# A change to a kernel

A Trainium2 kernel in raw Bass. Each change is traced through the code before it is run; then its result is given, and at the end why.

## The inputs

From the reference program:

~~~python
D_MODEL = 1024
BATCH = 1
SEQ = 512
DEPTH = 1
GRID_W = 64
CTX_LEN = 256
MIX_WIDTH = D_MODEL
RWKV_WIDTH = MIX_WIDTH // 2
HEAD_SIZE = 64
RWKV_HEADS = RWKV_WIDTH // HEAD_SIZE
FNET_WIDTH = MIX_WIDTH - RWKV_WIDTH
FNET_GROUPS = 8
FNET_GROUP_W = FNET_WIDTH // FNET_GROUPS
DECAY_LORA = 64
ICLR_LORA = 64
GATE_LORA = 128
N_DIR = 2
SHIFT_WIDTH = 3 * RWKV_WIDTH + N_DIR * (DECAY_LORA + ICLR_LORA + GATE_LORA)
IN_WIDTH = SHIFT_WIDTH + FNET_WIDTH
N_EXPERTS = 32
TOP_K = 4
D_FF = D_MODEL
SWIGLU_LIMIT = 7.0
SWIGLU_ALPHA = 1.702
EXPERT_BLOCK = 128
DEEPNORM_ALPHA = (2.0 * DEPTH) ** 0.25
DEEPNORM_BETA = (8.0 * DEPTH) ** -0.25
LN_EPS = 1e-5
GN_EPS = 64e-5
DEPTH_2 = 2
HEAD_DIM = 64
Q_BLOCK = 128
ROPE_THETA = 10000.0
EPS = 1e-6
NSA_HEADS = 8
NSA_KV_GROUPS = 2
NSA_CMP_LEN = 32
NSA_CMP_STRIDE = 16
NSA_CMP_HIDDEN = 128
NSA_SEL_LEN = 64
NSA_SEL_TOPK = 16
NSA_WINDOW = 512
FORCE_SCORE = 1e9
NSA_WIDTH = NSA_HEADS * HEAD_DIM
NSA_KV_WIDTH = NSA_KV_GROUPS * HEAD_DIM
def setup_inputs(seed=0):
    out = dict(first_inputs(seed))
    for name, value in second_inputs(seed + 1).items():
        if name != "x":
            out[name + "_2"] = value
    return out
def setup_inputs(seed=0):
    import zlib
    import numpy as np
    out = dict(_drawn_inputs(seed))
    spreads = {}
    factors = {'c_ctx': 2.88,
     'b_ada': 3.591,
     'w2_decay': 8.0,
     'a0': 3.39,
     'a2_iclr': 3.948,
     'r_k': 7.457,
     'k_k': 5.135,
     'k_a': 5.708,
     'gn_g': 8.0,
     'gn_b': 8.0,
     'b_fno': 8.0,
     'b_router': 8.0,
     'b1': 8.0,
     'b2': 8.0,
     'norm_g_2': 3.075,
     'mem_norm_g_2': 8.0,
     'nsa_q_norm_2': 8.0,
     'nsa_k_norm_2': 8.0,
     'cmp_pe_k_2': 8.0,
     'cmp_pe_v_2': 4.24,
     'fox_q_norm_2': 8.0,
     'fox_k_norm_2': 8.0,
     'mem_q_norm_2': 8.0,
     'mem_k_norm_2': 8.0}
    for name, (base, spread) in spreads.items():
        noise = np.random.default_rng([zlib.crc32(name.encode()), seed]).standard_normal(out[name].shape)
        drawn = base * np.exp(spread * noise) if base else spread * noise
        out[name] = __import__('jax').numpy.asarray(drawn.astype(out[name].dtype))
    for name, factor in factors.items():
        out[name] = (out[name] * factor).astype(out[name].dtype)
    return out
~~~

## The kernel

This version passes the check below. Parts that the changes do not touch are left out, as marked.

~~~python
from contextlib import ExitStack, contextmanager
import numpy as np
import concourse.bass as bass
from concourse import mybir
F32 = mybir.dt.float32
F32R = mybir.dt.float32r
I32 = mybir.dt.int32
U32 = mybir.dt.uint32
ALU = mybir.AluOpType
ACT = mybir.ActivationFunctionType
AX_X = mybir.AxisListType.X
P = 128
D = 1024
KD = D // P
SEQ = 512
# ... lines 16 to 22 left out
HS = 64
SHIFT = 2048
FN = 512
E = 32
TOPK = 4
CH = 64
# ... lines 29 to 34 left out
LIMIT = 7.0
SW_ALPHA = 1.702
# ... lines 37 to 45 left out
RING = 20
LATE_SLOTS = 4
EARLY = 9
RING_AT = 229344 - RING * 8192
# ... lines 50 to 109 left out
        at, where, parts = 0, {}, []
# ... lines 111 to 127 left out
def stage(nc, *names):
    keep = ExitStack()
    sems = [keep.enter_context(nc.semaphore(f"{n}_{LEFT['turn']}")) for n in names]
    for s in LEFT["sems"]:
        nc.gpsimd.sem_clear(s)
    with nc.Block() as block:
        yield (block, *sems)
    LEFT["keep"].close()
    LEFT["keep"], LEFT["sems"], LEFT["turn"] = keep, sems, 1 - LEFT["turn"]
# ... lines 137 to 144 left out
    shape = list(ap.shape)
    shape[axis] = n
# ... lines 147 to 175 left out
def front(nc, A, ps, T, Q, ring, first_weights, H, spill):
    S = T["s"]
    nq = 4
    ada_names = [f"ada_in{i}" for i in range(len(ring))]
    with stage(nc, *ada_names, "lat_in", "ctx_in", "tab_in", "col_in", "ln_in", "c_in", "w_first", "sig_ready", "wide_ready", "prod", "part_out",
               "cols", "mapped", "sel_ready", "var_ready", "root_ready", "scaled", "turned", "turned_out", "normed", "spilled", "hi_done", "lo_done",
               "dve_step", "pool_step") as sems:
        block, ada_in = sems[0], sems[1:1 + len(ring)]
# ... lines 184 to 216 left out
        def _(act):
# ... lines 218 to 245 left out
            for v, k in jobs:
                act.activation(result(v, k, "hi"), rows_at(v, k), ACT.Identity, bias=Q["map"][:, k, v:v + 1],
                               scale=Q["map"][:, KD + k, v:v + 1]).then_inc(hi_done, 1)
# ... lines 249 to 285 left out
                dve.tensor_tensor(x[:, t, :], x[:, t, :], Q["bias"][:, :], ALU.add).then_inc(normed, 1)
# ... lines 287 to 300 left out
                dve.tensor_tensor(result(v, k, "lo"), h, result(v, k, "hi").bitcast(F32), ALU.subtract).then_inc(lo_done, 1)
# ... lines 302 to 356 left out
def project_in(nc, A, bank, T, H, ring, whi, wlo, F, rows_out, cleared):
# ... lines 358 to 360 left out
    with stage(nc, *names, "mu_in", "mu_ready", "lat", "ctx", "padded", "kept", "dve_step", "padded_used", "shift_done", "squashed", "w_hi", "w_lo",
               "wf_zeroed", "tab_in", "par_in", "mix_in") as sems:
        block, w_in = sems[0], sems[1:1 + nb]
        mu_in, mu_ready, lat, ctx, padded, kept, dve_step, padded_used, shift_done, squashed, w_hi, w_lo, wf_zeroed, tab_in, par_in, mix_in = sems[1 + nb:]
# ... lines 365 to 398 left out
        def _(pe):
            for j in range(tiles):
# ... lines 401 to 403 left out
                high, low = whi[j % 2], wlo[j // 2 % nb][:, :, (j % 2) * P:(j % 2) * P + P]
# ... lines 405 to 414 left out
        def _(act):
# ... lines 416 to 422 left out
            for j in range(tiles):
# ... lines 424 to 448 left out
                act.activation(T["mT"][:, j, SEQ:ALLT], bank[2 * (j % 2) + 1][:, 0:CTX], ACT.Copy,
                               scale=T["mu"][:, 1, j:j + 1]).then_inc(kept, 1)
# ... lines 451 to 492 left out
    for part in range(2):
# ... lines 494 to 496 left out
        mm = pe.matmul(ps[:, bank, m * 256:(m + 1) * 256], rows[:, k, m * P:(m + 1) * P], weights[:, k, :, :].rearrange("p s d -> p (s d)"),
                       start=(k == 0), stop=(k == KD - 1))
    return mm
def keep_head(sp, kvrows, made, l, c, kept):
    for part in range(2):
        sp.dma_start(kvrows[l, part].rearrange("(m p) (h d) -> p m h d", p=P, h=4)[:, :, c, :], made[:, :, part * P:(part + 1) * P]).then_inc(kept, 16)
def rwkv_prepare(nc, A, ps, T, W, c, memt, kvrows, kv1_in):
    S = T["s"]
# ... lines 505 to 508 left out
    with stage(nc, "low", "sig", "sq_in", "sumsq", "capped", "root", "inverse", "spread", "exp_in", "exps", "rk_ready", "rk_sum",
# ... lines 510 to 528 left out
        def _(pe):
            cut = slice(c * P, (c + 1) * P)
            def lower(d, i):
                lo, hi = HS * d, HS * d + HS
# ... lines 533 to 616 left out
        def _(dve):
            done = Chain(dve, dve_step)
            done(dve.tensor_scalar(W["kk"][:, :], k, par[:, 6:7], None, ALU.mult))
# ... lines 620 to 642 left out
                dve.scalar_tensor_tensor(out=W["arow"][:, d, 0:2 * TT, 1, :], in0=chunked[0], scalar=par[:, 4 + d:5 + d],
                                         in1=chunked[1], op0=ALU.mult, op1=ALU.mult).then_inc(rk_ready, 1)
            dve.wait_ge(spread, 1)
            done(dve.tensor_tensor(W["kk"][:, :], W["kk"][:, :], wide(1), ALU.mult))
            for d in range(2):
# ... lines 648 to 652 left out
                for c2 in range(2):
                    mine, place = slice(CH * c2, CH * c2 + CH), slice(CH * (1 - c2), CH * (1 - c2) + CH)
                    last = dve.scalar_tensor_tensor(out=ar[:, :, 0, place], in0=tiles(W["kk"][:, :])[:, :, mine], scalar=-1.0,
                                                    in1=tiles(W["e1"][:, d, :])[:, :, mine], op0=ALU.mult, op1=ALU.mult)
# ... lines 657 to 667 left out
        to = T["mT"][:, c + 4 * i, 0:256 * n].rearrange("p (k n) -> p k n", k=n)
# ... lines 669 to 674 left out
def rwkv_chunks(nc, A, ps, T, W, c, memt, kv0_in):
    S = T["s"]
# ... lines 677 to 683 left out
    halves = [slice(0, HS), slice(HS, P)]
# ... lines 685 to 698 left out
    with stage(nc, "eyes", "scores", "masked", "seeded", "turned", "moved", "y_begun", "x_begun", "akv", "akv_out",
# ... lines 700 to 702 left out
        y_prod, y_out, x_prod, x_out, t_prod, t_out = (by_group[i * nq:(i + 1) * nq] for i in range(6))
# ... lines 704 to 890 left out
        def _(dve):
# ... lines 892 to 916 left out
            def tail(g):
# ... lines 918 to 926 left out
                for c2 in range(2):
                    mine = slice(4 * g + c2, 4 * g + 4, 2)
# ... lines 929 to 944 left out
        at = (4 + 2 * c + q) * 512
        for half in range(2):
            sp.dma_start(W["ada"][2 * q + half], w[:, 4 * half:4 * half + 4, at:at + 512]).then_inc(ada_in, 16)
    at = (4 + 2 * c) * 512
    sp.dma_start(W["adab"][:, :], A["b_ada"][:, at:at + 1024]).then_inc(ada_in, 16)
def rwkv_close(nc, A, ps, T, W, c, memt, kvrows, kv0_in, kv1_in, ada_in, mods, mods_kept):
    S = T["s"]
    order = [[LATCH + i for i in range(NCH - LATCH)] + list(range(LATCH)),
             [NCH - 1 - i for i in range(NCH - LATCH)] + [LATCH - 1 - i for i in range(LATCH)]]
    halves = [slice(0, HS), slice(HS, P)]
    GATES, SEEN, HEADS, MODS, SUMS, TURNED = 2, 4, 6, 0, 2, 7
    with stage(nc, "zeroed", "moved0", "moved1", "state0", "state1", "seen", "based", "gates", "gate_kept", "shaped", "var_in", "root", "rw", "turned",
# ... lines 957 to 1001 left out
                pool.tensor_tensor(W["part"][0:1, q, :], W["part"][0:1, q, :], W["adab"][:, q * 512:(q + 1) * 512], ALU.add).then_inc(part_full, 1)
# ... lines 1003 to 1055 left out
        def _(act):
# ... lines 1057 to 1072 left out
            act.activation(T["mixT"][:, c, :], ps[:, TURNED, :], ACT.Copy).then_inc(mixed, 1)
            act.wait_ge(mixed, 1)
        @block.vector
        def _(dve):
# ... lines 1077 to 1085 left out
            for h in range(2):
                mine = W["yr"][:, :, :, h * HS:(h + 1) * HS].rearrange("p t d s -> p (t d) s")
# ... lines 1088 to 1102 left out
def fourier(nc, A, ps, T, B, Y, memt):
    F = T["b"]
    halves = SEQ // 2
    with stage(nc, "folded", "folded_out", "chan", "chan_out", "pos", "pos_out", "mem_in", "mg_in", "mt", "mt_out", "mean_in", "root", "memt_kept",
# ... lines 1107 to 1118 left out
        def _(dve):
# ... lines 1120 to 1129 left out
            dve.tensor_scalar(T["memrs"][:, :], T["memrs"][:, :], 1.0 / D, RMS_EPS, ALU.mult, ALU.add).then_inc(mean_in, 1)
# ... lines 1131 to 1179 left out
        def _(act):
# ... lines 1181 to 1188 left out
            for j in range(4):
                act.wait_ge(pos, j + 1)
                act.activation(B["spec"][:, j, 0:halves], ps[:, 4 + j, 0:halves], ACT.Identity, bias=B["bf"][:, j:j + 1]).then_inc(pos_out, 1)
def mix_out(nc, A, ps, T, spill, H, K, N, kvrows, mods, mods_kept):
    S = T["s"]
    with stage(nc, "w_in0", "w_in1", "w_in2", "w_in3", "x_in", "gate_in", "mod_in", "row_hi", "row_lo", "hi_done", "lo_done", "prod", "dve_step", "pool_step",
               "kv_in", "kv_mean", "kv_root") as sems:
        block, w_in, (x_in, gate_in, mod_in, row_hi, row_lo, hi_done, lo_done, prod, dve_step, pool_step, kv_in, kv_mean, kv_root) = sems[0], sems[1:5], sems[5:]
# ... lines 1197 to 1200 left out
        def _(sp):
            for q in range(4):
                n, part = q // 2, q % 2
                sp.dma_start(K["raw"][q][:, :, :], w[:, 4 * part:4 * part + 4, n * 512:(n + 1) * 512]).then_inc(w_in[q], 16)
# ... lines 1205 to 1208 left out
            sp.dma_start(N["g1"][:, :], mods[0, 0:D].partition_broadcast(P)).then_inc(gate_in, 16)
            sp.dma_start(x[:, :, :], spill[:, 0:4096].rearrange("p (t d) -> p t d", t=TT)).then_inc(x_in, 16)
            sp.dma_start(N["gain"][:, :], A["ln1_g"].partition_broadcast(P)).then_inc(mod_in, 16)
            sp.dma_start(N["bias"][:, :], A["ln1_b"].partition_broadcast(P)).then_inc(mod_in, 16)
            sp.dma_start(N["shift"][:, :], mods[0, D:2 * D].partition_broadcast(P)).then_inc(mod_in, 16)
            sp.dma_start(N["scale"][:, :], mods[0, 2 * D:3 * D].partition_broadcast(P)).then_inc(mod_in, 16)
# ... lines 1215 to 1220 left out
            done(pool.tensor_tensor(N["scale"][:, :], N["scale"][:, :], N["gain"][:, :], ALU.mult))
        @block.tensor
        def _(pe):
            pe.wait_ge(row_lo, 4)
            for q in range(4):
                n, part = q // 2, q % 2
                pe.wait_ge(lo_done, q + 1)
                for m in range(TT):
                    o, at = ps[:, 4 * n + m, :], slice(m * P, (m + 1) * P)
                    for k in range(4):
                        kk = 4 * part + k
# ... lines 1232 to 1238 left out
        def _(act):
            for j in range(4):
                act.activation(H["hi"][:, 2 * j:2 * j + 2, :], T["mixT"][:, 2 * j:2 * j + 2, :], ACT.Copy).then_inc(row_hi, 1)
            for q in range(4):
                act.wait_ge(w_in[q], 16)
                act.activation(K["hi"][q][:, :, :], K["raw"][q][:, :, :], ACT.Copy).then_inc(hi_done, 1)
# ... lines 1245 to 1247 left out
        def _(dve):
            done = Chain(dve, dve_step)
            for j in range(4):
                at = slice(2 * j, 2 * j + 2)
                dve.wait_ge(row_hi, j + 1)
                dve.tensor_tensor(H["lo"][:, at, :], T["mixT"][:, at, :], H["hi"][:, at, :].bitcast(F32), ALU.subtract).then_inc(row_lo, 1)
            for q in range(4):
                dve.wait_ge(hi_done, q + 1)
                dve.tensor_tensor(K["lo"][q][:, :, :], K["raw"][q][:, :, :], K["hi"][q][:, :, :].bitcast(F32), ALU.subtract).then_inc(lo_done, 1)
# ... lines 1257 to 1269 left out
            for n in range(2):
                cut = slice(n * 512, (n + 1) * 512)
                for m in range(TT):
                    dve.wait_ge(prod, TT * n + m + 1)
                    done(dve.tensor_tensor(N["gated"][:, m % 2, :], ps[:, 4 * n + m, :], N["g1"][:, cut], ALU.mult))
                    done(dve.scalar_tensor_tensor(out=x[:, m, cut], in0=x[:, m, cut], scalar=ALPHA, in1=N["gated"][:, m % 2, :], op0=ALU.mult, op1=ALU.add))
                    done(dve.bn_stats(six[:, m, n, :], x[:, m, cut]))
def settle(nc, A, ps, T, R, M, N, spill, rows_in, raw_in, stored, kmt):
    S = T["s"]
    JK = TT * TOPK
# ... lines 1280 to 1298 stand in the diff
                sp.wait_ge(kept, t + 1)
                sp.dma_start(spill[:, t * D:(t + 1) * D], x[:, t, :]).then_inc(saved, 16)
            sp.wait_ge(saved, 16 * TT)
        @block.gpsimd
        def _(pool):
            done = Chain(pool, pool_step)
            done(pool.memset(M["none"][:, :], 0))
            done(pool.memset(M["yrow"][:, :], 0.0))
            pool.wait_ge(h_ready, TT)
            for t in range(TT):
# ... lines 1309 to 1318 stand in the diff
                pe.wait_ge(h_ready, t + 1)
                if t >= 2:
                    pe.wait_ge(ht_out, t - 1)
                for k in range(KD):
                    mm = pe.transpose(ps[:, 2 * (t % 2) + k // 4, (k % 4) * P:(k % 4) * P + P], h[:, t, k * P:(k + 1) * P], S("ident"))
                mm.then_inc(turned, 1)
            def logits(t):
                pe.wait_ge(ht_out, t + 1)
                o = ps[:, 4, t * E:(t + 1) * E]
# ... lines 1328 to 1353 left out
            for tt in range(TT):
                last = pe.matmul(ps[:, 5, P:P + E], S("ones"), R["sel"][:, tt, :], start=(tt == 0), stop=(tt == TT - 1))
            last.then_inc(rank, 1)
            pe.wait_ge(gated, 1)
            for tt in range(TT):
                last = pe.transpose(ps[0:E, 6, tt * P:(tt + 1) * P], R["gates"][:, tt, :], S("ident"))
            last.then_inc(gt_turned, 1)
            pe.wait_ge(listed, 1)
            for j in range(JK):
                for lanes in (slice(0, 64), slice(64, P)):
# ... lines 1364 to 1366 left out
        def _(act):
            act.wait_ge(var_ready, 1)
            act.activation(mv[:, :, 1], mv[:, :, 1], ACT.Sqrt).then_inc(root_ready, 1)
# ... lines 1370 to 1372 left out
            act.wait_ge(scaled, 1)
            for t in range(TT):
                act.activation(x[:, t, :], x[:, t, :], ACT.Identity, scale=mv[:, t, 1:2], bias=N["minus"][:, t:t + 1]).then_inc(normed, 1)
            for t in range(TT):
                act.wait_ge(turned, t + 1)
                act.activation(N["hT"][:, :, t * P:(t + 1) * P], ps[:, 2 * (t % 2):2 * (t % 2) + 2, :].rearrange("p b (k s) -> p (b k) s", s=P),
                               ACT.Copy).then_inc(ht_out, 1)
                act.dma_start(rows_in[t * P:(t + 1) * P, :], h[:, t, :]).then_inc(stored, 16)
# ... lines 1381 to 1388 stand in the diff
            act.activation(T["g4"][:, :, :], T["g4"][:, :, :], ACT.Exp).then_inc(e4, 1)
            act.wait_ge(gt_turned, 1)
            act.activation(T["gT"][:, :], ps[0:E, 6, :], ACT.Copy).then_inc(gt_out, 1)
            act.wait_ge(gt_out, 1)
            act.wait_ge(kt_saved, 16 * LAYERS)
        @block.vector
        def _(dve):
# ... lines 1396 to 1398 left out
            dve.tensor_scalar(mv[:, :, 1], mv[:, :, 1], LN_EPS, None, ALU.add).then_inc(var_ready, 1)
            dve.wait_ge(root_ready, 1)
            done(dve.reciprocal(mv[:, :, 1], mv[:, :, 1]))
            dve.scalar_tensor_tensor(out=N["minus"][:, :], in0=mv[:, :, 0], scalar=-1.0, in1=mv[:, :, 1], op0=ALU.mult, op1=ALU.mult).then_inc(scaled, 1)
            for t in range(TT):
                dve.wait_ge(normed, t + 1)
                dve.tensor_tensor(h[:, t, :], x[:, t, :], N["scale"][:, :], ALU.mult).then_inc(taken, 1)
                dve.wait_ge(taken, t + 1)
                dve.tensor_tensor(h[:, t, :], h[:, t, :], N["shift"][:, :], ALU.add).then_inc(h_ready, 1)
# ... lines 1408 to 1412 left out
            dve.tensor_tensor(T["g4"][:, :, :], R["m8"][:, :, 0:TOPK], bc(R["m8"][:, :, 0], 2, TOPK), ALU.subtract).then_inc(top, 1)
# ... lines 1414 to 1430 left out
            done(dve.tensor_tensor(R["part"][:, :, :], R["eq"][:, :, :], bc(g4, 2, E), ALU.mult))
# ... lines 1432 to 1453 left out
                done(dve.tensor_reduce(dst, R["part"][:, :, :], AX_X, ALU.add))
# ... lines 1455 to 1457 left out
            done(dve.tensor_copy(T["slot"][:, :], R["row"][:, :]))
# ... lines 1459 to 1467 left out
            done(dve.tensor_tensor(pairs, place, bc(S("iota")[:, 0:E], 1, E), ALU.mult))
# ... lines 1469 to 1471 left out
            done(dve.tensor_scalar(R["list"][:, :], ps[:, 7, 0:MAXB], 2.0, S("halves")[:, 64:65], ALU.mult, ALU.add))
def piece_source(A, e, s):
    w1 = A["w1"][0, e].rearrange("(k p) n -> p k n", p=P)
    w2 = A["w2"][0, e].rearrange("(k p) n -> p k n", p=P)
    if s < 8:
        return w1[:, 2 * (s % 4):2 * (s % 4) + 2, (s // 4) * D:(s // 4 + 1) * D]
    return w2[:, 2 * (s - 8):2 * (s - 8) + 2, :]
def experts(nc, A, ps, T, R, M, raw_in, stored, cleared, gathered, rows_in, rows_out):
    S = T["s"]
    NP, NS, EU = 12, RING, RING // int(np.gcd(RING, 12))
    HT = 64
# ... lines 1483 to 1491 stand in the diff
            return r, lambda top=MAXB - 1: eng.snap(r, min_val=first, max_val=top)
        def blocks_of(eng, e):
            return eng.value_load(R["nblki"][0:1, bass.ds(e, 1)], min_val=1, max_val=SEQ // HT)
        def expert_at(eng, e):
            return eng.value_load(R["order"][0:1, bass.ds(e, 1)], min_val=0, max_val=E - 1)
        @block.sync
        def _(sp):
            r, now = counter(sp, "sp_blocks")
            def reload(e, j, count):
                sp.reg_add(r, r, blocks_of(sp, e))
                w = now(MAXB)
                for s in range(count):
                    slot, ahead = (NP * j + s) % NS, NS + s
                    if s == 0 or ahead % NP == 0:
                        source = expert_at(sp, e + ahead // NP)
                    sp.wait_ge(used, w * NP + s + 1)
                    sp.dma_start(M["raw"][:, (slot + LATE_SLOTS) % RING, :, :], piece_source(A, source, ahead % NP)).then_inc(raw_in[slot], 16)
            sp.wait_ge(gathered, 16)
            for g in range(EARLY, NS):
                if g == NP:
                    source = expert_at(sp, 1)
                sp.dma_start(M["raw"][:, (g + LATE_SLOTS) % RING, :, :], piece_source(A, 0 if g < NP else source, g % NP)).then_inc(raw_in[g], 16)
            whole = (E * NP - NS) // NP // EU
            with sp.Fori(0, whole) as i:
                for j in range(EU):
                    reload(i * EU + j, j, NP)
            for e in range(whole * EU, E):
                left = E * NP - NS - NP * e
                if left > 0:
                    reload(e, e % EU, min(NP, left))
# ... lines 1522 to 1565 stand in the diff
                    w = now()
                    def piece(s):
                        slot, turn_no = (NP * j + s) % NS, (NP * j + s) // NS
                        pe.wait_ge(raw_in[slot], i * (16 * EU * NP // NS) + (16 * turn_no + 16))
                        for k in range(2):
                            kk = 2 * (s % 4) + k
                            for h in range(2):
                                part = slice(HT * h, HT * h + HT)
                                if s < 8:
# ... lines 1575 to 1581 stand in the diff
                        for i2 in range(2):
                            o, x = ps[:, ROWS_T, (2 * p + i2) * P:(2 * p + i2 + 1) * P], M["arow"][:, p, i2 * P:(i2 + 1) * P]
                            if p:
                                mm = pe.transpose(o, x, S("ident"))
                                continue
                            for part in (slice(0, HT), slice(HT, P)):
                                mm = pe.matmul(o[part, :], x[:, part], S("ident"), start=True, stop=True)
                        mm.then_inc(at, 1)
                    pe.wait_ge(x_out, w + 1)
# ... lines 1591 to 1596 left out
                    piece(6)
                    turn_act(0)
                    piece(7)
                    pe.wait_ge(y_out, w + 1)
                    pe.wait_ge(at_out, 2 * w + 1)
                    piece(8)
# ... lines 1603 to 1622 stand in the diff
            def write(at_row):
                for h in range(2):
                    act.dma_start(rows_out[bass.ds(at_row, HT), h * 512:(h + 1) * 512], M["yrow"][HT * h:HT * h + HT, :]).then_inc(written, 16)
            def rows_turned(w):
                act.wait_ge(turned, w + 2)
                act.activation(M["xT"][:, :, :].rearrange("p (b k) s -> p k b s", b=2), ps[:, TURNED, :].rearrange("p (k b s) -> p k b s", k=4, b=2), ACT.Copy).then_inc(x_out, 1)
            act.wait_ge(cleared, 64)
            write(0)
            rows_turned(0)
            with act.Fori(0, E) as e:
                with act.Fori(0, blocks_of(act, e)) as _:
# ... lines 1634 to 1640 stand in the diff
                        dst = M["aT"][:, 4 * p:4 * p + 4, :].rearrange("p (h i) s -> p i h s", h=2)
                        act.activation(dst, src, ACT.Copy).then_inc(at_out, 1)
                    sigmoid(0)
                    act_out(0)
                    sigmoid(1)
                    act_out(1)
                    rows_turned(w + 1)
                    act.wait_ge(written, w * 32 + 32)
                    act.wait_ge(used, w * NP + 2 * NP)
                    act.activation(M["yrow"][:, :], ps[:, OUT, :], ACT.Copy).then_inc(y_out, 1)
                    act.wait_ge(y_out, w + 2)
                    write(w * HT)
                    act.reg_add(r, r, 1)
            act.wait_ge(written, now(MAXB) * 32 + 32)
            act.activation(M["yrow"][:, 0:1], M["yrow"][:, 0:1], ACT.Copy)
        @block.vector
# ... lines 1657 to 1669 stand in the diff
                        dve.wait_ge(mixed, w * 4 + 2 * p + 2)
                        dve.wait_ge(sig, 2 * w + p + 1)
                        dve.tensor_tensor(M["arow"][:, p, :], li, M["arow"][:, p, :], ALU.mult).then_inc(acted, 1)
                    swiglu(0)
                    swiglu(1)
                    dve.reg_add(r, r, 1)
def combine(nc, A, ps, T, x, G, spill, rows, rows_out, mods):
    S = T["s"]
    with stage(nc, "x_in", "par_in", "b2_in", "weighed", "summed", "var_ready", "root_ready", "dve_step") as (
            block, x_in, par_in, b2_in, weighed, summed, var_ready, root_ready, dve_step):
        @block.sync
        def _(sp):
            sp.dma_start(G["b2"][:, :], A["b2"][0]).then_inc(b2_in, 16)
            sp.dma_start(G["gate"][:, :], mods[0, 3 * D:4 * D].partition_broadcast(P)).then_inc(par_in, 16)
            sp.dma_start(x[:, :, :], spill[:, 0:4096].rearrange("p (t d) -> p t d", t=TT)).then_inc(x_in, 16)
            sp.dma_start(G["gain"][:, :], A["ln2_g"][0].partition_broadcast(P)).then_inc(par_in, 16)
            sp.dma_start(G["bias"][:, :], A["ln2_b"][0].partition_broadcast(P)).then_inc(par_in, 16)
        @block.gpsimd
        def _(pool):
            for j in range(TT * TOPK):
                pool.indirect_dma_start(G["row"][:, j, :], None, rows_out, bass.IndirectOffsetOnAxis(ap=T["slot"][:, j:j + 1], axis=0)).then_inc(rows[j // TOPK], 16)
        @block.tensor
        def _(pe):
# ... lines 1693 to 1698 left out
            for tt in range(TT):
# ... lines 1700 to 1704 left out
                mm.then_inc(summed, 1)
# ... lines 1706 to 1708 left out
        def _(act):
            for t in range(TT):
                act.wait_ge(var_ready, t + 1)
                act.activation(mv[:, t, 1:2], mv[:, t, 1:2], ACT.Sqrt).then_inc(root_ready, 1)
        @block.vector
        def _(dve):
            done = Chain(dve, dve_step)
            def add_rows(t):
# ... lines 1717 to 1720 left out
                dve.wait_ge(summed, t + 1)
# ... lines 1722 to 1726 left out
                dve.tensor_scalar(mv[:, t, 1:2], mv[:, t, 1:2], LN_EPS, None, ALU.add).then_inc(var_ready, 1)
            def norm(t):
                dve.wait_ge(root_ready, t + 1)
# ... lines 1730 to 1732 left out
                done(dve.tensor_tensor(x[:, t, :], x[:, t, :], G["bias"][:, :], ALU.add))
# ... lines 1734 to 1740 left out
def project_z(nc, A, l, ps, T, L, x, X, ss, Z, silu, sg, sq, r, hi_t, lo_t, raw, hi, lo):
    S = T["s"]
# ... lines 1743 to 1752 left out
    normed = [(place[n][:, :, a:b].rearrange("p t (h s) -> p t h s", s=size), gains, size) for n, a, b, gains, size in (
        (0, 0, 512, [(0, 8, L["qg"][:, :])], HS), (1, 256, 512, [(0, 2, L["kg"][:, 1, :]), (2, 2, L["kg"][:, 2, :])], HS),
        (2, 0, 512, [(0, 8, L["fqg"][:, :])], HS), (3, 0, 512, [(0, 8, L["fkg"][:, :])], HS), (4, 0, 512, [(0, 4, L["mqg"][:, :])], P))]
    turned = [place[0].rearrange("p t (h s) -> p t h s", s=HS), place[1][:, :, 128:512].rearrange("p t (h s) -> p t h s", s=HS)]
    count = parts * len(pieces)
    landed = {q: 16 * sum(len(pieces[p // parts]) for p in range(q % nr, q + 1, nr)) for q in range(count)}
    with stage(nc, *[f"raw_in{i}" for i in range(nr)], "hi_done", "lo_done", "used", "prod", "prod_out", "sig", "silu_out", "mean_in", "root", "dve_step",
               "gain_in", "rest_in", "sums", "row_mean", "row_root", "h_ready", "h_turned", "row_hi", "row_lo") as sems:
        block, raw_in, rest = sems[0], sems[1:1 + nr], sems[1 + nr:]
        hi_done, lo_done, used, prod, prod_out, sig, silu_out, mean_in, root, dve_step = rest[:10]
        gain_in, rest_in, sums, row_mean, row_root, h_ready, h_turned, row_hi, row_lo = rest[10:]
# ... lines 1764 to 1766 left out
        def _(sp):
            sp.dma_start(X["ng"][:, :], A["norm_g_2"][l].partition_broadcast(P)).then_inc(gain_in, 16)
            for q in range(count):
# ... lines 1770 to 1776 left out
                for a, b in pieces[n]:
                    sp.dma_start(raw[q % nr][:, :, to:to + b - a], w[:, step * part:step * part + step, a:b]).then_inc(raw_in[q % nr], 16)
                    to += b - a
        @block.tensor
        def _(pe):
            for t in range(TT):
                pe.wait_ge(h_ready, t + 1)
# ... lines 1784 to 1786 left out
            for q in range(count):
                n, part = q // parts, q % parts
                pe.wait_ge(lo_done, q + 1)
                for m in range(4):
# ... lines 1791 to 1798 left out
                    for k in range(step):
                        kk = step * part + k
# ... lines 1801 to 1813 left out
                last.then_inc(used, 1)
# ... lines 1815 to 1817 left out
        def product_done(eng, n, m):
            if m < 3:
                eng.wait_ge(prod, n * 3 + m + 1)
            else:
                eng.wait_ge(used, (n + 1) * parts)
        @block.scalar
        def _(act):
            def high(q):
                act.wait_ge(raw_in[q % nr], landed[q])
                if q >= nh:
                    act.wait_ge(used, q - nh + 1)
# ... lines 1829 to 1835 left out
                act.activation(hi[q % nh][cut], raw[q % nr][cut], ACT.Copy).then_inc(hi_done, 1)
# ... lines 1837 to 1847 left out
            for q in range(count):
# ... lines 1849 to 1855 left out
                if q % parts == parts - 1:
                    for m in range(4):
# ... lines 1858 to 1862 left out
                        else:
# ... lines 1864 to 1866 left out
                            act.activation(sg[:, j % 2, :], ps[:, (n % 2) * 4 + m, :], ACT.Sigmoid).then_inc(sig, 1)
        @block.vector
        def _(dve):
# ... lines 1870 to 1878 left out
            def scaled(j):
# ... lines 1880 to 1953 left out
    S = T["s"]
# ... lines 1955 to 2061 left out
def attention(nc, ps, T, Z, units, outs, loads=()):
    S = T["s"]
    NB = 3
    with stage(nc, "scores", "top", "expd", "normed", "pt", "pt_out", "pv", "o_out", "dve_step", "loaded") as (
# ... lines 2066 to 2078 left out
        def _(pe):
            def score(i):
# ... lines 2081 to 2085 left out
                for e in range(len(jobs[0])):
                    for x in range(2):
                        a, b, lo, hi = jobs[x][e]
# ... lines 2089 to 2171 left out
                    dve.tensor_tensor(o["to"], o["from"], o["silu"], ALU.mult).then_inc(o_out, 1)
def turn_and_forget(nc, ps, bank, T, Z, L, groups):
    S = T["s"]
    F_BANK = 4
    with stage(nc, "turned", "evac_v", "evac_a", "eased", "sq", "logf", "cum", "blank", "cum_out", "low_out", "dve_step") as (
# ... lines 2177 to 2226 left out
        def _(dve):
# ... lines 2228 to 2247 left out
            for at, sign in rows:
                high = Z["cc"][0:8, sign, :].bitcast(F32)
# ... lines 2250 to 2257 left out
def finish(nc, A, ps, T, U, l, x, oT, raw, hi, lo):
# ... lines 2259 to 2267 left out
    with stage(nc, *[f"raw_in{i}" for i in range(nr)], "hi_done", "lo_done", "used", "gates", "branch", "sg", "mul", "o_hi", "o_lo", "summed",
               "u_turned", "u_hi", "u_lo", "out_used", "out_prod", "out_added", "dve_step") as sems:
        block, raw_in, rest = sems[0], sems[1:1 + nr], sems[1 + nr:]
        (hi_done, lo_done, used, gates, branch, sg, mul, o_hi, o_lo, summed, u_turned, u_hi, u_lo, out_used, out_prod, out_added, dve_step) = rest
# ... lines 2272 to 2296 left out
        def _(pe):
# ... lines 2298 to 2301 left out
            def merged(q, tt):
# ... lines 2303 to 2312 left out
                for k in range(4):
                    kk, at = base + k, slice(tt * P, (tt + 1) * P)
# ... lines 2315 to 2327 left out
            def out_piece(i):
# ... lines 2329 to 2331 left out
                for k, m in order:
                    kk, at = 4 * part + k, slice(m * P, (m + 1) * P)
# ... lines 2334 to 2363 left out
        def _(act):
            def high(q):
# ... lines 2366 to 2393 left out
        def _(dve):
# ... lines 2395 to 2404 left out
            def gated(q, tt):
# ... lines 2406 to 2417 left out
                else:
                    dve.tensor_tensor(u, u, U["tmp"][:, :], ALU.add).then_inc(summed, 1)
                    dve.wait_ge(summed, n * TT + tt + 1)
# ... lines 2421 to 2430 left out
            for i, c in enumerate(ORDER):
                dve.wait_ge(o_hi, i + 1)
                dve.tensor_tensor(U["ol"][:, c:c + 2, :], oT[:, c:c + 2, :], U["oh"][:, c:c + 2, :].bitcast(F32), ALU.subtract).then_inc(o_lo, 1)
# ... lines 2434 to 2460 left out
def split_ring(s, sb, tag, place, step, n):
    raw = [place[:, step * i:step * i + step, :] for i in range(12 // step)]
    hi = [sb(s, f"{tag}hi{i}", [P, step, 512], F32R) for i in range(n)]
    lo = [sb(s, f"{tag}lo{i}", [P, step, 512], F32R) for i in range(n)]
# ... lines 2465 to 2472 left out
def program(nc, A, out):
# ... lines 2474 to 2480 left out
    with ExitStack() as top:
        def sb(ctx, name, shape, dt=F32):
            return ctx.enter_context(nc.sbuf_tensor(name, shape, dt))
        top.enter_context(nc.allow_non_contiguous_dma(reason="vectors of a few thousand elements, channel by partition"))
        psum = top.enter_context(nc.psum_tensor("ps", [P, 8, 512], F32))
        ps = psum[:, :, :]
# ... lines 2487 to 2503 left out
        N = {"stats": sb(top, "stats1", [P, 96]), "minus": sb(top, "minus1", [P, TT])}
        at = RING_AT + (LATE_SLOTS + EARLY) * 8192
        for n, shape in {"kvr": [P, 2 * LAYERS, 512], "x1": [P, TT, D], "hT": [P, KD, SEQ], "gain": [P, D], "bias": [P, D], "scale": [P, D], "shift": [P, D]}.items():
            N[n] = nc.alloc_sbuf_tensor_at("mid_" + n, shape, F32, offset=at)
            at += 4 * int(np.prod(shape[1:]))
        with ExitStack() as mix:
# ... lines 2510 to 2513 left out
            with ExitStack() as mt:
# ... lines 2515 to 2523 left out
                with ExitStack() as ft:
# ... lines 2525 to 2533 left out
                    with ExitStack() as one:
# ... lines 2535 to 2541 left out
                        with ExitStack() as s:
                            Q = {n: sb(s, "fr_" + n, shape) for n, shape in {
# ... lines 2544 to 2567 left out
                with ExitStack() as s:
# ... lines 2569 to 2582 left out
                    for c in range(4):
# ... lines 2584 to 2588 left out
                        with ExitStack() as q:
                            for n, shape in {"m": [P, 3, 8, 256], "xy": [P, 3, 2, 512]}.items():
                                W[n] = sb(q, f"unit{c}_" + n, shape)
                            rwkv_chunks(nc, A, ps, T, W, c, memt, kv0_in)
                        with ExitStack() as q:
                            for n, shape in {"states": [P, 2, NCH, HS], "base": [P, 1024], "mean": [P, 16], "var": [P, 16], "big": [P, 1024],
                                             "gate": [P, 1024], "kvout0": [P, 2, 2 * P], "ada3": [P, 4, 512],
                                             "part": [P, 2, 512], "adab": [1, 1024]}.items():
# ... lines 2597 to 2599 left out
            with ExitStack() as s:
                H = {n: sb(s, "mix_" + n, [P, KD, SEQ], F32R) for n in ("hi", "lo")}
                raw_at = nc.sbuf_base
                K = {"raw": [sb(s, f"o_raw{i}", [P, 4, 512]) for i in range(4)],
                     "lo": [nc.alloc_sbuf_tensor_at(f"o_lo{i}", [P, 4, 512], F32R, offset=raw_at + 8192 * i) for i in range(4)],
                     "hi": [sb(s, f"o_hi{i}", [P, 4, 512], F32R) for i in range(4)]}
                for n, shape in {"g1": [P, D], "both": [P, D], "gated": [P, 2, 512], "mkg": [P, LAYERS, P], "kr": [P, 16]}.items():
                    N[n] = sb(s, "mo_" + n, shape)
                mix_out(nc, A, ps, T, spill, H, K, N, kvrows, mods, mods_kept)
        x = sb(top, "x", [P, TT, D])
        raw_in = [top.enter_context(nc.semaphore(f"raw_in{i}")) for i in range(RING)]
        stored = top.enter_context(nc.semaphore("rows_stored"))
        with ExitStack() as route:
            T["g4"] = sb(route, "g4", [P, TT, TOPK])
            T["slot"] = sb(route, "row_slot", [P, TT * TOPK], U32)
# ... lines 2615 to 2625 stand in the diff
                                     "where": [P, TT * TOPK, MAXB], "first": [P, E], "key": [P, E], "place": [P, E, E], "pairs": [P, E, E], "row": [P, TT * TOPK], "rank": [P, TT * TOPK], "blk": [P, TT * TOPK], "low": [P, TT * TOPK], "over": [P, E, 8], "nblk": [P, E],
                                     "who": [P, TT * TOPK, 64]}.items():
                        R[n] = sb(s, "rt_" + n, shape)
# ... lines 2629 to 2637 stand in the diff
                G = {n: sb(s, "c_" + n, shape) for n, shape in {"row": [P, TT * TOPK, D], "weight": [P, TT * TOPK, P], "gate": [P, D], "gain": [P, D], "bias": [P, D], "b2": [E, D],
                                                                "stats": [P, 96]}.items()}
                combine(nc, A, ps, T, x, G, spill, rows, rows_out, mods)
        T["mask"] = sb(top, "mask", [P, 2, P], F32R)
        T["headrow"] = sb(top, "headrow", [P, 8], F32R)
        with stage(nc, "copied") as (block, copied):
# ... lines 2644 to 2657 left out
def layer(nc, A, ps, bank, T, x, l, sb, kvrows, kmt):
    S = T["s"]
    ident = S("ident")
    with ExitStack() as lay:
        L = {n: sb(lay, "ly_" + n, shape) for n, shape in {
            "qg": [P, HS], "kg": [P, 3, HS], "fqg": [P, HS], "fkg": [P, HS], "mqg": [P, P], "fb": [P, 8]}.items()}
# ... lines 2664 to 2667 left out
        with ExitStack() as zs:
# ... lines 2669 to 2697 left out
            halves = [oT[:, 0:4, :].rearrange("p a b -> p (a b)").rearrange("p (l h) -> p l h", h=P), late[:, :].rearrange("p (l h) -> p l h", h=P)]
# ... lines 2699 to 2716 left out
            with ExitStack() as fox:
# ... lines 2718 to 2722 left out
                for c in range(4):
                    outs.append(result(c, 4 + c))
                    for i in range(TT):
                        n = (i + 1) * P
                        unit = {"n": n, "gate": None, "out": c, "joint": None, "lanes": []}
                        for side in range(2):
                            at, h = slice(HS * side, HS * side + HS), 2 * c + side
                            pick = T["headrow"][at, h:h + 1]
# ... lines 2731 to 2805 left out
~~~

## The check

Each version is built for the chip and then run in the instruction-level simulator with its race detector on. The run must end, and the outputs must be finite and agree with the reference within bounds. A version can fail by a data race, a semaphore race, a deadlock, NaN or inf, wrong values, a read of memory that it has not written, or a refusal by the build. The simulator fills memory that was never written with NaN and refuses most reads of bytes that still belong to an earlier tile. The race detector takes semaphore waits and drains, with what follows from them, as order. Queue order serves between TensorE's matmuls and transposes, except in the row-tile case below; on another engine it does not order a compute instruction's write after an earlier compute instruction's read, whatever the distance. It also counts as data races, when nothing orders them, two engines on one PSUM bank and 32-partition quadrant, reads included; two matmuls from different row tiles of one tiling mode into one bank and quadrant; and two Pool instructions in which different Q7 cores both read or both write the same 16 partitions, the cores being counted from each operand's start partition. A wait on an engine's compute instruction covers its earlier compute instructions. Most reads of SBUF or PSUM bytes last written under another tensor's name are refused, padding included.

## Change 1, to the kernel above

~~~diff
--- before.py
+++ after.py
@@ -1280,19 +1280,16 @@
     x, h = N["x1"], N["hrow"]
     mv = N["stats"][:, 0:2 * TT].rearrange("p (t s) -> p t s", s=2)
     six = N["stats"][:, 16:16 + 12 * TT].rearrange("p (t h s) -> p t h s", h=2, s=6)
-    with stage(nc, "b_in", "var_ready", "root_ready", "scaled", "normed", "taken", "h_ready", "kept", "saved", "turned", "ht_out", "high", "pool_step",
+    with stage(nc, "var_ready", "root_ready", "scaled", "normed", "taken", "h_ready", "kept", "saved", "turned", "ht_out", "pool_step",
                "in_", "logit", "logit_out", "top", "e4", "sel", "gated", "rank", "gt_turned", "gt_out", "listed", "list_prod", "dve_step",
                "kt", "kt_out", "kt_saved") as (
-            block, b_in, var_ready, root_ready, scaled, normed, taken, h_ready, kept, saved, turned, ht_out, high, pool_step,
+            block, var_ready, root_ready, scaled, normed, taken, h_ready, kept, saved, turned, ht_out, pool_step,
             in_, logit, logit_out, top, e4, sel, gated, rank, gt_turned, gt_out, listed, list_prod, dve_step,
             kt, kt_out, kt_saved):
         @block.sync
         def _(sp):
             sp.dma_start(R["wr"][:, :, :], A["w_router"][0].rearrange("(k p) e -> p k e", p=P)).then_inc(in_, 16)
             sp.dma_start(R["br"][:, :], A["b_router"]).then_inc(in_, 16)
-            b1 = A["b1"][0].rearrange("e (p h n) -> h e p n", p=2, h=2)
-            for i in range(4):
-                sp.dma_start(N["b1r"][E * i:E * i + E, :].rearrange("e (p n) -> e p n", p=2), b1[i // 2]).then_inc(b_in, 16)
             for g in range(EARLY):
                 sp.dma_start(M["raw"][:, (g + LATE_SLOTS) % RING, :, :], piece_source(A, g // 12, g % 12)).then_inc(raw_in[g], 16)
             for t in range(TT):
@@ -1309,10 +1306,6 @@
                 done(pool.tensor_tensor(x[:, t, :], x[:, t, :], N["gain"][:, :], ALU.mult))
                 pool.tensor_tensor(x[:, t, :], x[:, t, :], N["bias"][:, :], ALU.add).then_inc(kept, 1)
                 pool.wait_ge(kept, t + 1)
-            pool.wait_ge(high, 1)
-            for i in (1, 3):
-                lo = slice(E * i, E * i + E)
-                done(pool.tensor_tensor(M["b12"][lo, :], N["b1r"][lo, :], M["b12"][lo, :].bitcast(F32), ALU.subtract))
         @block.tensor
         def _(pe):
             def turn_rows(t):
@@ -1381,8 +1374,6 @@
             act.wait_ge(kt_out, 2 * LAYERS)
             for l in range(LAYERS):
                 act.dma_start(kmt[l].rearrange("p h t -> p (h t)"), N["kmT"][:, l * 1024:(l + 1) * 1024]).then_inc(kt_saved, 16)
-            act.wait_ge(b_in, 64)
-            act.activation(M["b12"][:, :], N["b1r"][:, :], ACT.Copy).then_inc(high, 1)
             act.wait_ge(logit, 1)
             act.activation(R["lg"][:, :, :], ps[:, 4, 0:TT * E].rearrange("p (t e) -> p t e", e=E), ACT.Copy).then_inc(logit_out, 1)
             act.wait_ge(top, 1)
@@ -1483,9 +1474,9 @@
     TURNED, ROWS_T = 4, 3
     WIDE = (0, 1)
     OUT = 2
-    with stage(nc, "used", "indexed", "picked", "bias_done", "turned", "x_out", "biased", "mixed", "sig", "acted", "at", "at_out",
+    with stage(nc, "used", "indexed", "bias_in", "ready", "spread", "turned", "x_out", "summed", "biased", "mixed", "sig", "acted", "at", "at_out",
                "y_out", "written") as (
-            block, used, indexed, picked, bias_done, turned, x_out, biased, mixed, sig, acted, at, at_out, y_out, written):
+            block, used, indexed, bias_in, ready, spread, turned, x_out, summed, biased, mixed, sig, acted, at, at_out, y_out, written):
         def counter(eng, name, first=0):
             r = eng.alloc_register(name)
             eng.reg_mov(r, first)
@@ -1522,44 +1513,38 @@
         @block.gpsimd
         def _(pool):
             r, now = counter(pool, "pool_blocks")
+            pool.sem_inc(spread, 1)
             def gather(w):
                 pool.wait_ge(stored, 16 * TT)
                 pool.wait_ge(indexed, w + 1)
                 pool.indirect_dma_start(M["xrow"][:, :], None, rows_in.rearrange("t (h d) -> (t h) d", h=2), bass.IndirectOffsetOnAxis(ap=M["index"][:, :], axis=0)).then_inc(gathered, 16)
             with pool.Fori(0, E) as e:
                 mine = expert_at(pool, e)
+                pool.wait_ge(spread, e + 1)
+                first_bias = A["b1"][0, mine].rearrange("(p h n) -> h p n", p=2, h=2)
+                for part in range(2):
+                    pool.dma_start(M["biasrow"][32 * part:P:64, :].rearrange("h (p n) -> h p n", p=2), first_bias).then_inc(bias_in, 16)
                 with pool.Fori(0, blocks_of(pool, e)) as _:
                     w = now()
                     pool.wait_ge(turned, w + 1)
                     pool.tensor_tensor(M["index"][:, :], R["list"][:, bass.ds(w, 1)], M["none"][:, :], ALU.add).then_inc(indexed, 1)
                     gather(w)
-                    pool.wait_ge(bias_done, w + 1)
-                    pool.tensor_tensor(M["pick"][:, :], S("eye32")[:, bass.ds(mine, 1)].to_broadcast([P, P]), S("halves"),
-                                       ALU.mult).then_inc(picked, 1)
                     pool.reg_add(r, r, 1)
             w = now(MAXB)
             pool.wait_ge(turned, w + 1)
             pool.tensor_tensor(M["index"][:, :], R["list"][:, 0:1], M["none"][:, :], ALU.add).then_inc(indexed, 1)
             gather(w)
-            pool.wait_ge(bias_done, w + 1)
-            pool.tensor_tensor(M["pick"][:, :], S("eye32")[:, 0:1].to_broadcast([P, P]), S("halves"), ALU.mult).then_inc(picked, 1)
         @block.tensor
         def _(pe):
             r, now = counter(pe, "pe_blocks")
             pe.sem_inc(used, NP)
             pe.sem_inc(turned, 1)
-            pe.sem_inc(bias_done, 1)
             pe.sem_inc(y_out, 1)
             def turn_rows(w):
                 pe.wait_ge(gathered, w * 16 + 16)
                 for k in range(KD // 2):
                     mm = pe.transpose(ps[:, TURNED, k * P:(k + 1) * P], M["xrow"][:, k * P:(k + 1) * P], S("ident"))
                 mm.then_inc(turned, 1)
-            def bias(w):
-                pe.wait_ge(picked, w + 1)
-                for p in range(2):
-                    mm = pe.matmul(ps[:, WIDE[p], :], M["pick"][:, :], M["b12"][:, p * 512:(p + 1) * 512], start=True, stop=False)
-                mm.then_inc(bias_done, 1)
             def expert(i, j):
                 e = i * EU + j
                 with pe.Fori(0, blocks_of(pe, e)) as _:
@@ -1575,7 +1560,7 @@
                                     o, x = ps[part, WIDE[s // 4], :], M["xT"][:, kk, :]
                                 else:
                                     o, x = ps[part, OUT, :], M["aT"][:, kk, :]
-                                mm = pe.matmul(o, x, M["raw"][:, (slot + LATE_SLOTS) % RING, k, h * 512:(h + 1) * 512], start=(s >= 8 and kk == 0), stop=(kk == 7))
+                                mm = pe.matmul(o, x, M["raw"][:, (slot + LATE_SLOTS) % RING, k, h * 512:(h + 1) * 512], start=(kk == 0), stop=(kk == 7))
                         mm.then_inc(used, 1)
                     def turn_act(p):
                         pe.wait_ge(acted, 2 * w + p + 1)
@@ -1603,20 +1588,16 @@
                     piece(9)
                     turn_act(1)
                     turn_rows(w + 1)
-                    bias(w + 1)
                     pe.wait_ge(at_out, 2 * w + 2)
                     piece(10)
                     piece(11)
                     pe.reg_add(r, r, 1)
             turn_rows(0)
-            bias(0)
             with pe.Fori(0, E // EU) as i:
                 for j in range(EU):
                     expert(i, j)
             for j in range(E % EU):
                 expert(E // EU, j)
-            for p in range(2):
-                pe.matmul(ps[:, WIDE[p], :], M["pick"][:, :], M["b12"][:, p * 512:(p + 1) * 512], start=False, stop=True)
         @block.scalar
         def _(act):
             r, now = counter(act, "act_blocks")
@@ -1634,7 +1615,7 @@
                     w = now()
                     def sigmoid(p):
                         act.wait_ge(biased, 2 * w + p + 1)
-                        act.activation(M["arow"][:, p, :], M["gl"][:, p, 0, :], ACT.Sigmoid, scale=SW_ALPHA).then_inc(sig, 1)
+                        act.activation(M["arow"][:, p, :], M["gl"][:, p, 0:512:2], ACT.Sigmoid, scale=SW_ALPHA).then_inc(sig, 1)
                     def act_out(p):
                         act.wait_ge(at, 2 * w + p + 1)
                         src = ps[:, ROWS_T, 2 * p * P:2 * (p + 1) * P].rearrange("p (i h s) -> p i h s", i=2, h=2)
@@ -1657,13 +1638,19 @@
         def _(dve):
             r, now = counter(dve, "dve_blocks")
             with dve.Fori(0, E) as e:
+                dve.wait_ge(bias_in, e * 32 + 32)
+                dve.memset(M["one"][:, :], 1.0).then_inc(ready, 1)
+                dve.stream_shuffle(M["bias"][:, :], M["biasrow"][:, :], [0] * 32).then_inc(spread, 1)
+                dve.wait_ge(spread, e + 2)
                 with dve.Fori(0, blocks_of(dve, e)) as _:
                     w = now()
                     def swiglu(p):
                         dve.wait_ge(used, w * NP + NP + 4 * p + 4)
-                        gl, li = M["gl"][:, p, 0, :], M["gl"][:, p, 1, :]
-                        dve.tensor_scalar(gl, ps[:, WIDE[p], 0:511:2], LIMIT, None, ALU.min).then_inc(biased, 1)
-                        dve.tensor_scalar(li, ps[:, WIDE[p], 1:512:2], LIMIT, -LIMIT, ALU.min, ALU.max).then_inc(mixed, 1)
+                        u, gl, li = M["gl"][:, p, :], M["gl"][:, p, 0:512:2], M["gl"][:, p, 1:512:2]
+                        dve.tensor_tensor(u, ps[:, WIDE[p], :], M["bias"][:, p * 512:(p + 1) * 512], ALU.add).then_inc(summed, 1)
+                        dve.wait_ge(summed, 2 * w + p + 1)
+                        dve.tensor_scalar(gl, gl, LIMIT, None, ALU.min).then_inc(biased, 1)
+                        dve.tensor_scalar(li, li, LIMIT, -LIMIT, ALU.min, ALU.max).then_inc(mixed, 1)
                         dve.wait_ge(biased, 2 * w + p + 1)
                         dve.wait_ge(mixed, w * 4 + 2 * p + 1)
                         dve.scalar_tensor_tensor(out=li, in0=li, scalar=1.0, in1=gl, op0=ALU.add, op1=ALU.mult).then_inc(mixed, 1)
@@ -2615,11 +2602,10 @@
             T["gT"] = sb(route, "gT", [E, SEQ])
             with ExitStack() as moe:
                 R = {"nblki": sb(moe, "nblki", [P, E], I32), "order": sb(moe, "order", [P, E], I32), "list": sb(moe, "list", [P, MAXB], U32)}
-                M = {"raw": nc.alloc_sbuf_tensor_at("raw", [P, RING, 2, D], F32, offset=RING_AT), "b12": sb(moe, "ex_b12", [P, D], F32R),
+                M = {"raw": nc.alloc_sbuf_tensor_at("raw", [P, RING, 2, D], F32, offset=RING_AT), "bias": sb(moe, "ex_bias", [P, D]),
                      "none": sb(moe, "ex_none", [P, 1], U32), "yrow": sb(moe, "ex_yrow", [P, 512])}
                 with ExitStack() as s:
                     N["hrow"] = x
-                    N["b1r"] = sb(s, "b1r", [P, D])
                     N["kmT"] = sb(s, "st_kmT", [P, LAYERS * 1024])
                     for n, shape in {"wr": [P, KD, E], "br": [1, E], "lg": [P, TT, E], "m8": [P, TT, 8], "i4f": [P, TT, TOPK], "sum4": [P, TT],
                                      "sel": [P, TT, E], "gates": [P, TT, E], "eq": [P, TT * TOPK, E], "part": [P, TT * TOPK, E],
@@ -2629,9 +2615,10 @@
                     R["i8"] = sb(s, "rt_i8", [P, TT, 8], U32)
                     settle(nc, A, ps, T, R, M, N, spill, rows_in, raw_in, stored, kmt)
                 with ExitStack() as s:
-                    for n, shape in {"arow": [P, 2, 256], "gl": [P, 2, 2, 256], "xrow": [P, 512], "xT": [P, KD, 64], "aT": [P, KD, 64]}.items():
+                    for n, shape in {"arow": [P, 2, 256], "gl": [P, 2, 512], "xrow": [P, 512], "xT": [P, KD, 64], "aT": [P, KD, 64]}.items():
                         M[n] = sb(s, "ex_" + n, shape)
-                    M["pick"] = sb(s, "ex_pick", [P, P], F32R)
+                    M["biasrow"] = sb(s, "ex_biasrow", [P, D])
+                    M["one"] = sb(s, "ex_one", [P, 1])
                     M["index"] = sb(s, "ex_index", [P, 1], U32)
                     experts(nc, A, ps, T, R, M, raw_in, stored, cleared, gathered, rows_in, rows_out)
             with ExitStack() as s:
~~~

### Trace

**1. The hunks, in order.**
- settle stage: semaphores `b_in` and `high` removed.
- settle SP: four DMAs into `N["b1r"]` removed.
- settle Pool: wait on `high` and two subtracts into `M["b12"]` removed.
- settle ACT: wait on `b_in` and the copy into `b12` removed.
- experts stage: `picked`, `bias_done` out; `bias_in`, `ready`, `spread`, `summed` in.
- experts Pool: `sem_inc(spread, 1)`; per expert a wait on `spread` and two DMAs into `biasrow`; the `pick` writes and `bias_done` waits go.
- experts PE: `bias()` and the closing matmuls removed; `start=(kk == 0)` for banks 0, 1, 2.
- experts ACT: sigmoid reads `gl[:, p, 0:512:2]`.
- experts DVE: per expert a memset of `one` and a shuffle `biasrow` to `bias`; per block an add of PSUM and `bias` into `u`.
- Allocation: `bias` replaces `b12`, `biasrow` replaces `pick`, `one` is new, `gl` becomes [P, 2, 512].

**2. Removed settle blocks.** `b_in` and `high` ordered only `b1r` and `b12`, which are both gone. Pool still ends on `pool.wait_ge(kept, t + 1)` and ACT on `kt_saved`.

**3. `spread` and `bias_in` counts.** Pool sets `spread` to 1. Expert 0: Pool waits for 1, issues two DMAs, `bias_in` reaches 32, DVE waits for 32, the shuffle makes `spread` 2, DVE waits for 2. Expert 15: Pool waits 16, DVE waits 512 and then 17. Expert 31: 32, 1024, 33.

Can expert e+1's DMAs fill expert e's wait? They issue after `spread >= e + 2`, which only shuffle e supplies, and that shuffle follows the `bias_in` wait. Each threshold therefore needs both DMAs in full. The same wait keeps the DMAs from overwriting `biasrow` under shuffle e.

**4. Deadlock.** Pool issues the DMAs of expert e after gathering the blocks of earlier experts, which needs `turned`. With one block per expert: shuffle 0, then Pool block 0 (`turned >= 1`, preset), Pool expert 1 (`spread >= 2`, met by shuffle 0), Pool block 1 (`turned >= 2`, from `turn_rows(0)`). PE's `turn_rows(1)` in block 0 needs gather 1. That needs only shuffle 0, issued before DVE's block 0. Pool runs ahead of DVE by one expert at most, and one is enough, so no cycle forms.

**5. Is every partition that the shuffle reads written?** `biasrow[0:128:64]` covers partitions 0 and 64; `biasrow[32:128:64]` covers 32 and 96. Both sides have shape [2, 2, 512], fp32, with the partition step in dim 0. The mask `[0] * 32` selects lane 0 of each group of 32, which are the four written partitions. The input operand `M["biasrow"][:, :]` names all 128 partitions, and 124 of them are never written under that name. Whether the simulator checks the whole operand or only the selected lanes, the Trainium skill does not say. This stays a possible refusal at the first shuffle.

Values: partitions 0 to 63 receive h=0 and 64 to 127 receive h=1. Column p·512+n holds b1[p·1024 + h·512 + n]. The matmul writes weight columns (s//4)·1024 + h·512 + n into `ps[part, WIDE[s // 4]]`, which is the same index.

**6. Accumulation flags.** Pieces 0 to 3 give kk = 0..7 in bank 0, and pieces 4 to 7 do so in bank 1. At kk = 0, h=0 starts partitions 0 to 63 and h=1 starts 64 to 127. The Trainium skill, "PSUM — Partial Sum Buffer", states that a first matmul clears the bits only on the quadrants it writes, so the two halves leave each other's bits intact.

**7. Banks 0 and 1 without `bias()`.** Block w+1's piece 0 overwrites bank 0, which DVE read in block w. PE waited `acted >= 2w+1` in `turn_act(0)` and `acted >= 2w+2` in `turn_act(1)`. Each `acted` increment is on a DVE instruction later than the PSUM read, and a wait covers earlier ones. Both banks are free before the next start.

**8. `gl` inside a block.** The add writes `u`; `dve.wait_ge(summed, 2 * w + p + 1)` (1, 2, then 3, 4) precedes the clamps. The clamps touch even and odd columns, so their bytes are disjoint, although the two ranges interleave. The sigmoid follows `biased`. The next block's add overwrites `u`, read by the sigmoid and by the `acted` multiply. DVE waited on `sig` for the first. For the second, `used >= (w+1)·12 + 12 + 4p + 4` comes from PE pieces issued after both `turn_act` waits of block w. That chain orders it.

**9. The shuffle overwrites `bias`.** The last reader is the add of `swiglu(1)` in the previous expert's final block. DVE waited on `summed` for that add before leaving the block, so the write is ordered. The first read follows `dve.wait_ge(spread, e + 2)`.

**10. The memset of `one`.** It runs once per expert on the same four bytes per partition, and nothing waits on `ready`. Is memset e+1 ordered after memset e? The shuffle is DVE's next instruction after memset e, and DVE waits on it through `spread >= e + 2`. A wait on an engine's compute instruction covers its earlier compute instructions, so the two writes are ordered. At e = 0 the stage boundary separates it from the earlier owner of those bytes. `ready` ends at 32, with no wait for it to race with, and the next stage clears it.

**11. Removed `bias_done` waits on Pool.** They guarded only `pick`. `index` is rewritten after `turned >= w + 1`, which follows the PE wait on `gathered`, as before. The final gather is awaited by `turn_rows` of the last block.

**12. Space and legality.** In settle `b1r` frees 4096 bytes. In experts `gl` is 2·512·4 = 4096 bytes, as 2·2·256·4 was 4096 before. `biasrow` is 4096 against 512 for `pick`, plus `one`: about 3.6 KiB more. The experts scope is about 16 KiB, while settle at the same base holds `place` and `pairs` at 4096 bytes each and `who` at 4096, besides `kmT`, `eq`, `part` and `where`, so experts stays below it. The add has one PSUM input and one SBUF input, which DVE allows. The Pool DMA uses a register index `mine`; SP does so in the passing code, but the Trainium skill does not say whether the build accepts it with a stepped partition destination on Pool.

**13. Weighing.** No fault is certain: the counts, the orders and the bias layout all close. The riskiest new access is the shuffle's read of `biasrow`. Its timing is closed by `dve.wait_ge(bias_in, e * 32 + 32)`, and its selected lanes by the slices `32 * part:P:64`. The remaining risks, in order: a refusal over the 124 unwritten partitions, a build refusal of the Pool DMA, and a race flagged on the interleaved clamps. A pass is forecast by a narrow margin.

Verdict before the run: it passes the check (chance of passing: 56 in 100).

### Result

The version read memory that it had not written, or went out of bounds.

~~~text
RuntimeError: Attempt to read data for sbuf tensor ex_biasrow (id: 227) accessed memory that's potentially conflicting with
  - rt_eq (line 2470, 
~~~

## Trying a fix

Step 5 found this fault: the refused read of `ex_biasrow` (id 227) names 124 unwritten partitions; line 2470 is where `sb` allocates `rt_eq`, after which the message is cut. A repair must write every row under that name before the first DMA; a DVE memset can also give `spread`'s first count.

~~~diff
--- before.py
+++ after.py
@@ -1514,5 +1514,4 @@
         def _(pool):
             r, now = counter(pool, "pool_blocks")
-            pool.sem_inc(spread, 1)
             def gather(w):
                 pool.wait_ge(stored, 16 * TT)
@@ -1638,4 +1637,5 @@
         def _(dve):
             r, now = counter(dve, "dve_blocks")
+            dve.memset(M["biasrow"][:, :], 0.0).then_inc(spread, 1)
             with dve.Fori(0, E) as e:
                 dve.wait_ge(bias_in, e * 32 + 32)
~~~

The memset writes all 128 partitions of `biasrow`. Pool's first wait on `spread` then orders the DMAs after it, and `bias_in` orders the shuffle after both. The counts stay as traced: 1 from the memset, e + 2 after shuffle e. No space is added, and the DVE memset waits for nothing, so no cycle forms. What remains is a later fault the refusal hid, chiefly a race flagged on the interleaved columns of `gl`. Chance of passing: 83 in 100.

The patched version passed the check.

The run confirms that the refusal is gone and that nothing behind it fails; the patched version was not run on a chip. The patch only quiets the check: the shuffle picks the same four loaded partitions, and `bias` gets the same values. It gives up the first DMAs' free start, now behind the memset. "must write every row under that name before the first DMA" is too strong: DMAs that fill all 128 partitions would also serve.

## Why change 1 failed

The deciding rule is the check's own: most reads of SBUF or PSUM bytes last written under another tensor's name are refused, padding included. The four partitions that the mask picks had been written under `biasrow`, so the refusal comes from the others: the whole operand counts as read.

Before the change no such gap existed: four DMAs of 32 rows each filled `b1r`, the ACT copy wrote all of `b12`, and Pool wrote all of `pick`.

The stale bytes never reach `bias`, so likely only the checker objects (on a chip: not run).

The trace in hindsight. Step 5 found the place: the operand "names all 128 partitions, and 124 of them are never written under that name". It then left the matter at "a possible refusal". The check's description already refuses most reads of bytes last written under another name, padding included, and it makes no exception for lanes that a mask leaves out. Step 12 noted that settle's tensors, `eq` among them, lie "at the same base", but used this only for space.

Step 13 is false in "No fault is certain". It closed only the timing and "its selected lanes", kept the 124 unwritten partitions as a mere risk, and so forecast a pass that did not come. No printed line of change 1 writes those partitions under that name, so the refusal does not depend on the schedule.

The counts in steps 3, 8 and 10 recount correctly. Step 12 has one slip that decides nothing: `biasrow` at 4096 bytes against 512 for `pick`, plus `one`, is 3588 bytes more before padding, about 3.5 KiB and not 3.6. The two lesser risks, the stepped Pool DMA and the interleaved clamps, stand unchanged in the patched version and were not flagged.

To carry over. When a new buffer is filled only in part and an instruction's input operand, such as a shuffle's, names all of it, compare the bytes that the operand names with those written under that buffer's name. A mask that selects only the written lanes does not keep the simulator from refusing the read.
